# A change to a kernel

A Trainium2 kernel in raw Bass. Each change is traced through the code before it is run; then its result is given, and at the end why.

## The inputs

From the reference program:

~~~python
D_MODEL = 1024
BATCH = 1
SEQ = 256
DEPTH = 2
N_MIXERS = 2
N_A_LAYERS = (DEPTH + N_MIXERS - 1) // N_MIXERS
N_B_LAYERS = DEPTH // N_MIXERS
ATTN_HEAD_DIM = 128
ATTN_HEADS = D_MODEL // ATTN_HEAD_DIM
MOBA_BLOCK = 256
MOBA_TOPK = 3
Q_CHUNK = 128
ROPE_THETA = 10000.0
SSM_EXPAND = 2
SSM_D_INNER = SSM_EXPAND * D_MODEL
SSM_HEAD_DIM = 64
SSM_HEADS = SSM_D_INNER // SSM_HEAD_DIM
SSM_GROUPS = 8
SSM_HEADS_PER_GROUP = SSM_HEADS // SSM_GROUPS
SSM_STATE = 128
SSM_CONV = 4
SSM_CHUNK = 128
SSM_CONV_DIM = SSM_D_INNER + 2 * SSM_GROUPS * SSM_STATE
SSM_IN_DIM = SSM_D_INNER + SSM_CONV_DIM + SSM_HEADS
D_FF = 2816
EPS = 1e-6
DEPTH_2 = 1
HG_HEADS = 8
HG_DK = 128
HG_DV = D_MODEL // HG_HEADS
HG_CHUNK = 64
RET_HEADS = 8
RET_DV = D_MODEL // RET_HEADS
RET_DK = RET_DV // 2
RET_CHUNK = 128
ROPE_BASE = 10000.0
HG_Q = HG_HEADS * HG_DK
HG_V = HG_HEADS * HG_DV
RET_Q = RET_HEADS * RET_DK
RET_V = RET_HEADS * RET_DV
D_IN = sum(SPLITS)
_drawn_inputs = setup_inputs
def setup_inputs(seed=0):
    out = dict(first_inputs(seed))
    for name, value in second_inputs(seed + 1).items():
        if name != "x":
            out[name + "_2"] = value
    return out
def setup_inputs(seed=0):
    import zlib
    import numpy as np
    out = dict(_drawn_inputs(seed))
    spreads = {}
    factors = {'attn_q_norm': 4.641,
     'attn_k_norm': 5.414,
     'ssm_conv_b': 3.041,
     'norm_g_2': 6.492,
     'b_ada_2': 6.115,
     'hg_lb_logits_2': 8.0,
     'hg_norm_g_2': 8.0,
     'ret_norm_g_2': 8.0}
    for name, (base, spread) in spreads.items():
        noise = np.random.default_rng([zlib.crc32(name.encode()), seed]).standard_normal(out[name].shape)
        drawn = base * np.exp(spread * noise) if base else spread * noise
        out[name] = __import__('jax').numpy.asarray(drawn.astype(out[name].dtype))
    for name, factor in factors.items():
        out[name] = (out[name] * factor).astype(out[name].dtype)
    return out
~~~

## The kernel

This version passes the check below. Parts that the changes do not touch are left out, as marked.

~~~python
from contextlib import ExitStack
import numpy as np
import concourse.bass as bass
from concourse import mybir
F32 = mybir.dt.float32
R32 = mybir.dt.float32r
I32 = mybir.dt.int32
U32 = mybir.dt.uint32
ALU = mybir.AluOpType
ACT = mybir.ActivationFunctionType
X_AXIS = mybir.AxisListType.X
P = 128
SEQ = 256
TT = SEQ // P
D = 1024
KD = D // P
FF = 2816
FC = 256
NFC = FF // FC
EPS = 1e-6
HEADS = 8
HD = 128
SCALE = HD ** -0.5
# ... lines 24 to 27 left out
SH = 32
HPG = SH // GROUPS
# ... lines 30 to 35 left out
HG_C = 64
LEVELS = 6
RH = 8
RDK = 64
# ... lines 40 to 81 left out
    keep = np.broadcast_to((np.arange(SEQ) % HG_C != 0) * 1.0, (P, SEQ))
# ... lines 83 to 98 left out
FFNS = ("ffn1_0", "ffn2_0", "ffn1_1", "ffn2_1")
FIRST_UNIT, UNITS = {}, 0
# ... lines 101 to 105 left out
def build(nc, w, out):
    with ExitStack() as ctx:
        sems = {}
        def sem(name):
            if name not in sems:
                sems[name] = ctx.enter_context(nc.semaphore(name))
            return sems[name]
        counts = {}
        def in_order(engine, name):
            def order(*instructions):
                for i in instructions:
                    i.then_inc(sem(name), 1)
                counts[name] = counts.get(name, 0) + len(instructions)
                engine.wait_ge(sem(name), counts[name])
            return order
        top = [-(-nc.sbuf_base // 64) * 64]
        def at(offset, name, shape, dt=F32):
# ... lines 123 to 126 left out
        def keep(name, shape, dt=F32):
            t, top[0] = at(top[0], name, shape, dt)
            return t
# ... lines 130 to 137 left out
        hT_hi, hT_lo = hT[:, :, 0, :], hT[:, :, 1, :]
# ... lines 139 to 149 left out
        sumsq = keep("sumsq", [P, 2, TT])
        meansq = keep("meansq", [P, TT])
        rstd = keep("rstd", [P, TT])
        half_rstd_and_use = keep("half_rstd_and_use", [P, TT + 1])
        half_rstd, table_use = half_rstd_and_use[:, 0:TT], half_rstd_and_use[:, TT:TT + 1]
        neg_half = keep("neg_half", [P, 2 * SH])
        gate2 = keep("gate2", [P, D])
# ... lines 157 to 162 stand in the diff
            a, n = FIRST[name]
            return const1[:, a:a + n]
        ident, ones = c1("ident"), c1("ones")
# ... lines 166 to 177 left out
        xn = norm("xn", [P, TT, D])
        ffn, _ = region(WORK + 7 * 8192)
        hidT = ffn("hidT", [P, 2, SEQ])
        hidT_parts = ((hidT_hi, hidT_lo), (ffn("odd_hidT_hi", [P, 2, SEQ], R32), ffn("odd_hidT_lo", [P, 2, SEQ], R32)))
# ... lines 182 to 188 left out
        late, _ = region(late_start)
# ... lines 190 to 221 left out
        xT = r("xT", [P, 2, 4, SEQ])
# ... lines 223 to 239 left out
        for zone in ("exp", "pair", "query", "key", "sum", "value", "ret_qk", "ret_v", "out_gate"):
            second[zone] = r_end[0]
            r_end[0] += 8192
        second["att"] = ffn_tiles
        def zoned(zone, name, shape, dt=F32, offset=0):
# ... lines 245 to 250 stand in the diff
        hg_q = zoned("query", "hg_q", [P, HEADS, SEQ])
        hg_k = zoned("key", "hg_k", [P, HEADS, SEQ])
        hg_b = zoned("sum", "hg_b", [P, HEADS, SEQ])
        hg_v = zoned("value", "hg_v", [P, TT, D])
        hg_joint = zoned("att", "hg_joint", [P, HEADS * TT, 2 * HG_C])
# ... lines 256 to 280 left out
        lb_top = r("lb_top", [P, HEADS])
        lb_e = r("lb_e", [P, 2, HEADS])
        hg_last = r("hg_last", [P, HEADS, SEQ // HG_C])
# ... lines 284 to 290 stand in the diff
        def halves_of(name, k0, n0, width=512):
            src = w[name][0].rearrange("(k p) n -> p k n", p=P)
# ... lines 293 to 301 left out
        def split_hi(act, unit, step=0, per=0):
# ... lines 303 to 306 left out
            if unit >= SLOTS:
                act.wait_ge(sem("unit_used"), n - (SLOTS - 1))
# ... lines 309 to 311 left out
            act.activation(to, src, ACT.Copy).then_inc(sem("hi_ready"), 1)
        def split_lo(dve, unit, step=0, per=0):
            if unit >= UNITS:
                return
            n, slot, _ = place(unit, step, per)
            dve.wait_ge(sem("hi_ready"), n + 1)
            to, src, hi = w_lo[:, slot, :], raw[:, slot, :], w_hi[:, slot, :]
            if unit == FIRST_UNIT["ssm_dt"]:
                to = step_weights(w_hi, slot)[:, :, SH:2 * SH]
                src, hi = (step_weights(part, slot)[:, :, 0:SH] for part in (raw, w_hi))
            dve.tensor_tensor(to, src, hi.bitcast(F32), ALU.subtract).then_inc(sem("lo_ready"), 1)
# ... lines 323 to 340 left out
        def linear_unit(pe, unit, k0, tiles, a_hi, a_lo, banks, ready=None):
# ... lines 342 to 357 left out
            m.then_inc(sem("unit_used"), 1)
# ... lines 359 to 368 left out
                m.then_inc(sem("unit_used" if t else first_done), 1)
        def turned_chunk(pe, unit, banks, ready=None, between=None):
            for j in range(2):
                hi, lo = use_unit(pe, unit + j)
# ... lines 373 to 389 left out
                m.then_inc(sem("unit_used"), 1)
# ... lines 391 to 395 left out
        def joint_chunk(pe, unit, banks, ready=None):
            for j in range(2):
                hi, lo = use_unit(pe, unit + j)
# ... lines 399 to 405 left out
                for kk in range(4):
                    k = 4 * j + kk
                    for c, b in enumerate(banks):
                        m = pe.matmul(psum[:, b, 0:SEQ], lo[:, kk, c * P:(c + 1) * P], hT_hi[:, k, :], start=False,
# ... lines 410 to 426 stand in the diff
                act.activation(xn[:, t, cs], x[:, t, cs], ACT.Square, scale=D ** -0.5, accum_out=sumsq[:, h, t:t + 1])\
                   .then_inc(sem("sumsq"), 1)
# ... lines 429 to 438 stand in the diff
                squares(act, n)
# ... lines 440 to 451 stand in the diff
        def rstd_count(n, t=0):
# ... lines 453 to 465 stand in the diff
            order(pool.tensor_scalar(meansq[:, :], sumsq[:, 0, :], 1.0, EPS, ALU.mult, ALU.add))
            pool.wait_ge(sem("sumsq"), 4 * (n + 1))
            order(pool.tensor_tensor(meansq[:, :], meansq[:, :], sumsq[:, 1, :], ALU.add))
            pool.tensor_tensor(rstd[:, :], meansq[:, :], neg_half[:, 0:TT], ALU.pow).then_inc(sem("rstd"), 1)
        def ffn_norm_pool(pool, n):
# ... lines 471 to 482 stand in the diff
                for unit in early:
                    split_lo(dve, unit)
                if not all_first:
                    hT_lo_tiles(dve, n, gain, range(4, KD))
            for unit in late:
# ... lines 488 to 500 stand in the diff
                return
            for k in range(KD):
                for t in range(TT):
                    if k % 4 == 0:
                        if n:
                            pe.wait_ge(sem("x_added"), 4 * (n - 1) + 2 * (k // 4) + t + 1)
                        else:
                            pe.wait_ge(sem("x_in"), 16 * TT)
                    m = pe.transpose(turned_x(n, k)[:, t * P:(t + 1) * P],
# ... lines 510 to 515 stand in the diff
            return u0, u0 + 2, u0 + 4, u0 + 3 * TAIL - 2
        def ffn_sp(sp, f, names, layer):
            first, second_, loop, last = ffn_units(f)
# ... lines 519 to 552 left out
        def ffn_pe(pe, f, n, before_last=None):
            done = NFC * FFNS.index(f)
            first, second_, loop, last = ffn_units(f)
            def gate_and_up(u, c, parity, step=0, per=0, ready=False):
                banks = pair_banks(parity)
                for j in range(2):
                    n_, slot, _ = place(u + j, step, per)
                    hi, lo = (part[:, slot, :].rearrange("p (k n) -> p k n", k=4) for part in (w_hi, w_lo))
# ... lines 561 to 567 left out
                            pe.wait_ge(sem("hT_hi"), KD * n + k + 1)
# ... lines 569 to 584 left out
                    m.then_inc(sem("unit_used"), 1)
            def banks_free(c):
                pe.wait_ge(sem("ffn_hid"), done + c - 1)
            def down(u, c, parity, step=0, per=0, start=False):
                n_, slot, _ = place(u, step, per)
                pe.wait_ge(sem("lo_ready"), n_ + 1)
                pe.wait_ge(sem("ffn_hidT"), done + c + 1)
                hi, lo = (part[:, slot, :].rearrange("p (k n) -> p k n", k=2) for part in (w_hi, w_lo))
                for k in range(2):
                    for t in range(TT):
                        a, b = (part[:, k, t * P:(t + 1) * P] for part in hidT_parts[parity])
                        for h in range(2):
                            to, cs = psum[:, 4 + 2 * t + h, :], slice(512 * h, 512 * h + 512)
                            pe.matmul(to, a, hi[:, k, cs], start=start and k == 0, stop=False)
                            pe.matmul(to, a, lo[:, k, cs], start=False, stop=False)
                            m = pe.matmul(to, b, hi[:, k, cs], start=False, stop=False)
                m.then_inc(sem("unit_used"), 1)
            def last_down(u, c):
# ... lines 603 to 618 stand in the diff
            gate_and_up(loop, 2, 0)
# ... lines 620 to 630 left out
            gate_and_up(last, TAIL, TAIL % 2)
            down(last + 2, TAIL - 2, TAIL % 2)
            down(last + 3, TAIL - 1, (TAIL - 1) % 2)
            if before_last:
# ... lines 635 to 641 stand in the diff
                act.wait_ge(sem("unit_used"), place(u + 1, step, per)[0] + 1)
                act.wait_ge(sem("ffn_hid"), done + c)
                for t in range(TT):
                    act.activation(silu_g[:, t, :], psum[:, pair_banks(parity)[t], 0:FC], ACT.Silu,
                                   scale=rstd[:, t:t + 1]).then_inc(sem("ffn_silu"), 1)
            def hidden_hi(c, parity):
                act.wait_ge(sem("ffn_turned"), len(BLOCKS) * (done + c + 1))
                act.activation(hidT_parts[parity][0][:, :, :], hidT[:, :, :], ACT.Copy).then_inc(sem("ffn_hidT_hi"), 1)
            split_hi(act, first + SLOTS)
            act.wait_ge(sem("rstd"), rstd_count(n))
            silu(first, 0, 0)
            split_hi(act, first + 1 + SLOTS)
            split_hi(act, second_ + SLOTS)
            hidden_hi(0, 0)
            silu(second_, 1, 1)
            split_hi(act, second_ + 1 + SLOTS)
            def chunk(u, c, parity, step=0, per=0):
                split_hi(act, u + SLOTS, step, per)
                hidden_hi(c - 1, 1 - parity)
                silu(u, c, parity, step, per)
                split_hi(act, u + 1 + SLOTS, step, per)
                split_hi(act, u + 2 + SLOTS, step, per)
            with act.Fori(0, TAIL // 2 - 1) as s:
                for i in range(2):
                    chunk(loop + 3 * i, 2 * s + 2 + i, i, s, 6)
            split_hi(act, last + SLOTS)
# ... lines 668 to 673 stand in the diff
            split_hi(act, last + 3 + SLOTS)
        def ffn_dve(dve, f, before_last=None, ada=None):
            done = NFC * FFNS.index(f)
            first, second_, loop, last = ffn_units(f)
            def times_gate(c, parity):
                dve.wait_ge(sem("ffn_silu"), TT * (done + c + 1))
                dve.wait_ge(sem("ffn_turned"), len(BLOCKS) * (done + c))
# ... lines 681 to 683 left out
            def turn(c):
                dve.wait_ge(sem("ffn_hid"), done + c + 1)
                dve.wait_ge(sem("ffn_hidT"), done + c)
# ... lines 687 to 691 left out
            def hidden_lo(c, parity):
                dve.wait_ge(sem("ffn_hidT_hi"), done + c + 1)
                hi, lo = hidT_parts[parity]
# ... lines 695 to 726 left out
            split_lo(dve, last + 1 + SLOTS)
            hidden_lo(TAIL, TAIL % 2)
            split_lo(dve, last + 2 + SLOTS)
# ... lines 730 to 744 stand in the diff
        def load_rows(engine, names, landed):
# ... lines 746 to 752 left out
        def start_pool(pool):
            pool.memset(neg_half[:, :], -0.5).then_inc(sem("neg_half"), 1)
            pool.wait_ge(sem("neg_half"), 1)
# ... lines 756 to 783 left out
        ADA_PIECES = 3
        ADA_ORDER = [(k, piece) for k in range(KD) for piece in range(ADA_PIECES)]
# ... lines 786 to 793 left out
                    pool.wait_ge(sem("ada"), ADA_PIECES * (k - 1))
# ... lines 795 to 800 left out
                dve.wait_ge(sem("ada"), ADA_PIECES * (k - 1) + piece + 1)
# ... lines 802 to 804 left out
                                     ALU.mult, ALU.add).then_inc(sem("ada"), 1)
# ... lines 806 to 853 left out
        def start_dve(dve):
# ... lines 855 to 859 left out
            def first_lo(k):
# ... lines 861 to 865 left out
                part = dve.tensor_tensor(w_lo[:, 0, cs], raw[:, 0, cs], w_hi[:, 0, cs].bitcast(F32), ALU.subtract)
                if k == 3:
                    part.then_inc(sem("lo_ready"), 1)
# ... lines 869 to 878 left out
        def rope_tables_dve(dve):
            dve.wait_ge(sem("trig"), 1)
            sin, cos = trig[:, 0, :, :], trig[:, 1, :, :]
            for g, name in enumerate(("q", "k")):
                for part, half, table, sign, h in (("cos", 0, cos, 1.0, 0), ("cos", 1, cos, 1.0, 1),
                                                   ("sin", 0, sin, -1.0, 1), ("sin", 1, sin, 1.0, 0)):
                    gain = gains[:, g:g + 1, h * HALF:(h + 1) * HALF].broadcast_to([P, TT, HALF])
                    dve.scalar_tensor_tensor(rope_c[name, part][:, :, half, :], table, sign, gain, ALU.mult, ALU.mult)\
# ... lines 887 to 912 stand in the diff
            return ap.rearrange("p t (h d) -> p t h d", d=HD)
        QKV_COLUMNS = (0, D, 512, D + 512, 2 * D, 2 * D + 512)
# ... lines 915 to 933 left out
        def attn_pe(pe):
# ... lines 935 to 945 left out
            def wo_tile(j, k, ts=range(TT), high=True, low=True):
                n = BY_ROWS[j][1]
                pe.wait_ge(sem("lo_ready" if low else "hi_ready"), u + j + 1)
                hi, lo = (part[:, (u + j) % SLOTS, :].rearrange("p (k n) -> p k n", k=4) for part in (w_hi, w_lo))
# ... lines 950 to 960 left out
                    m.then_inc(sem("unit_used" if t else "out_part"), 1)
# ... lines 962 to 1014 left out
            act.wait_ge(sem("rstd"), rstd_count(1))
# ... lines 1016 to 1020 left out
                    act.wait_ge(sem("unit_used"), u + i + 1)
# ... lines 1022 to 1066 left out
                act.wait_ge(sem("bias"), h + 1)
# ... lines 1068 to 1117 left out
            dve.wait_ge(sem("unit_used"), u + 3)
# ... lines 1119 to 1121 left out
                    dve.wait_ge(sem("unit_used"), u + 4)
# ... lines 1123 to 1161 left out
                   .then_inc(sem("bias"), 1)
# ... lines 1163 to 1182 left out
                dve.wait_ge(sem("unit_used"), u + units * (h + 1))
# ... lines 1184 to 1186 left out
        def add_half(dve, h, banks, ts=range(TT)):
            cs = slice(512 * h, 512 * h + 512)
            for t in ts:
                dve.tensor_tensor(x[:, t, cs], psum[:, banks[t], :], x[:, t, cs], ALU.add).then_inc(sem("x_added"), 1)
# ... lines 1191 to 1205 left out
        def ssm_sp(sp):
# ... lines 1207 to 1213 left out
            for i, (h, q) in enumerate(OUT_UNITS):
                u = FIRST_UNIT["ssm_out"] + i
                load_unit(sp, u, [(raw_unit(u % SLOTS)[:, k:k + 2, :], src)
# ... lines 1217 to 1224 stand in the diff
                slot = FIRST_UNIT["ssm_dt"] % SLOTS
                for k in range(KD):
                    m = pe.matmul(psum[:, 6, :], w_hi[:, slot, 2 * SH * k:2 * SH * k + P], hT[:, k, :, :], start=k == 0,
                                  stop=k == KD - 1)
                m.then_inc(sem("unit_used"), 1)
            def turn_steps():
                pe.wait_ge(sem("head_rows"), 1)
                pe.wait_ge(sem("step_parts"), 1)
                for t in range(TT):
                    for part in range(2):
                        at_ = part * SEQ + t * P
                        m = pe.matmul(psum[:, 7, (3 + t) * SH:(4 + t) * SH], step_rows[:, at_:at_ + P], fold[:, :],
                                      start=part == 0, stop=part == 1)
                m.then_inc(sem("dt_turned"), 1)
            for c in range(CHUNKS):
                if c == DT_CHUNK:
# ... lines 1241 to 1246 stand in the diff
                if 1 <= c <= X_CHUNKS:
                    ssm_turn(pe, c - 1)
# ... lines 1249 to 1258 left out
            def z_unit(j):
# ... lines 1260 to 1264 left out
                hi, lo = use_unit(pe, FIRST_UNIT["ssm_z"] + j)
# ... lines 1266 to 1272 left out
                m.then_inc(sem("unit_used"), 1)
# ... lines 1274 to 1345 left out
                act.wait_ge(sem("unit_used"), FIRST_UNIT["ssm_z"] + 2 * q + 2)
# ... lines 1347 to 1359 left out
                    act.wait_ge(sem("unit_used"), FIRST_UNIT["ssm_dt"] + 1)
# ... lines 1361 to 1375 left out
                act.wait_ge(sem("unit_used"), u + 2)
# ... lines 1377 to 1522 left out
            group_rstd(2)
            group_rstd(3)
# ... lines 1525 to 1533 stand in the diff
            def differences(i):
                g, t = divmod(i, TT)
# ... lines 1536 to 1538 left out
                for hh in range(HPG):
                    h = HPG * g + hh
                    dve.scalar_tensor_tensor(cum(i)[:, hh, :], cum(i)[:, hh, :],
                                             per_token["a_sum"][:, t, h:h + 1], c1("causal_t"),
                                             ALU.subtract, ALU.add).then_inc(sem("ssm_diff"), 1)
# ... lines 1544 to 1657 left out
            dve.wait_ge(sem("unit_used"), u + 6)
# ... lines 1659 to 1662 left out
                    dve.wait_ge(sem("unit_used"), u + 8)
# ... lines 1664 to 1670 left out
        NT = len(TURNED)
# ... lines 1672 to 1678 left out
        def second_sp(sp):
# ... lines 1680 to 1687 left out
            sp.dma_start(out[0, 0:P, :], xn[:, 0, :]).then_inc(sem("stored"), 16)
            sp.wait_ge(sem("final_1"), 1)
            sp.dma_start(out[0, P:SEQ, D // 2:D], xn[:, 1, D // 2:D]).then_inc(sem("stored"), 16)
# ... lines 1691 to 1697 stand in the diff
                for k in range(4 * half, 4 * half + 4):
# ... lines 1699 to 1706 left out
            for i in range(TICKS):
# ... lines 1708 to 1710 left out
                hi, lo = use_unit(pe, u + 2 * NT + i)
# ... lines 1712 to 1721 left out
                m.then_inc(sem("unit_used"), 1)
# ... lines 1723 to 1734 left out
        def first_rows_of_out2(pe, unit, n, turn_m):
            hi, lo = use_unit(pe, unit)
# ... lines 1737 to 1752 left out
            m.then_inc(sem("unit_used"), 1)
# ... lines 1754 to 1764 left out
                    m.then_inc(sem("unit_used" if t and cs.stop == 512 else "down_part"), 1)
# ... lines 1766 to 1772 left out
        def second_pe_tick(pe, i):
# ... lines 1774 to 1826 left out
            if i == RET_SCORES:
                pe.wait_ge(sem("ret_T"), 4)
                for n in range(RH * TT):
                    j, odd, t = n // 4, n // 2 % 2, n % 2
                    rows, ts = slice(odd * RDK, (odd + 1) * RDK), slice(t * P, (t + 1) * P)
                    at_ = j % 2 * SEQ + t * P
# ... lines 1833 to 1867 left out
        def second_act(act):
# ... lines 1869 to 1890 stand in the diff
                n0, b = CHUNKS2[c], pair_banks(c)[0]
                src = psum[:, b:b + 2, :]
                cs = slice(n0 % D, n0 % D + 512)
                if n0 < HG_Z:
                    act.activation(hg_v[:, :, cs], src, ACT.Copy).then_inc(sem("in2_out"), 1)
                elif n0 < RQ:
                    act.activation(gate_a[:, :, cs], src, ACT.Silu).then_inc(sem("in2_out"), 1)
                elif n0 < RV:
                    act.activation(ret_qk[:, :, (n0 - RQ) // 512, :], src, ACT.Copy).then_inc(sem("in2_out"), 1)
                elif n0 < RZ:
                    act.activation(ret_v[:, :, cs], src, ACT.Copy).then_inc(sem("in2_out"), 1)
# ... lines 1902 to 1909 left out
            for c in range(NT):
                split_hi(act, u + 2 * c + SLOTS)
                act.wait_ge(sem("unit_used"), u + 2 * c + 2)
                act.activation(joint_out(c), joint_half(c, 1), ACT.Copy).then_inc(sem("in2_low"), 1)
# ... lines 1914 to 1939 left out
                act.wait_ge(sem("rstd"), rstd_count(7, t))
# ... lines 1941 to 2056 left out
            last_norm_pool(pool)
        def last_norm_pool(pool):
# ... lines 2059 to 2065 stand in the diff
            pool.wait_ge(sem("last_squares"), LAST_PIECES)
            pool.tensor_tensor(rstd[:, 1:2], last_ms[:, LAST_PIECES:LAST_PIECES + 1], neg_half[:, 0:1], ALU.pow)\
                .then_inc(sem("rstd"), 1)
        def across_tokens(row):
            return row.unsqueeze(1).broadcast_to([P, TT, row.shape[1]])
        def head_rstd_pool(pool, a):
            pool.wait_ge(sem("head_ss"), TT * (a + 1))
            order = in_order(pool, "gpsimd_order")
            order(pool.tensor_scalar(head_ms[:, a, :], head_ss[:, a, :], 1.0 / HD, EPS, ALU.mult, ALU.add))
            pool.tensor_tensor(head_rstd[:, a, :], head_ms[:, a, :], neg_half[:, 0:TT * HEADS], ALU.pow)\
                .then_inc(sem("head_rstd"), 1)
# ... lines 2077 to 2102 stand in the diff
            order(dve.tensor_scalar(lb_rest[:, :], lb[:, :], -1.0, 1.0, ALU.mult, ALU.add))
            u = FIRST_UNIT["in2"]
            for c in range(NT):
                split_lo(dve, u + 2 * c + SLOTS)
# ... lines 2107 to 2124 left out
                    dve.tensor_tensor_scan(hg_b[:, h, :], c2("keep"), hg_b[:, h, :], 0.0, ALU.mult, ALU.add)\
# ... lines 2126 to 2142 left out
            for n, (t, a, width) in enumerate(LAST):
                cs = slice(a, a + width)
                if t:
                    if n == len(LAST) - 1:
                        dve.wait_ge(sem("unit_used"), FIRST_UNIT["out2"] + 4)
                    elif a == 0:
                        dve.wait_ge(sem("unit_used"), FIRST_UNIT["out2"] + 3)
                    else:
                        dve.wait_ge(sem("down_part"), 3 * len(FFNS) + n)
                else:
                    dve.wait_ge(sem("down_part"), 3 * len(FFNS) + 1 + a // 512)
                bank = LAST_BANKS[n - 3] if n >= 3 else pair_banks(a // 512)[t]
                order(dve.tensor_tensor(scaled[:, t, cs], psum[:, bank, 0:width], gate2[:, cs], ALU.mult))
                dve.tensor_tensor(x[:, t, cs], scaled[:, t, cs], x[:, t, cs], ALU.add).then_inc(sem("x_added"), 1)
                if n == 1:
                    dve.wait_ge(sem("gain_in"), 32)
                    dve.wait_ge(sem("x_added"), 4 * 6 + 2)
                    for i in range(TT):
# ... lines 2161 to 2167 stand in the diff
                    if n > 3:
                        dve.wait_ge(sem("last_squares"), n - 3)
                    dve.tensor_tensor_reduce(scaled[:, t, cs], x[:, t, cs], x[:, t, cs], 1.0 / D, last_ms[:, n - 3:n - 2],
                                             ALU.mult, ALU.add, last_ms[:, n - 2:n - 1]).then_inc(sem("last_squares"), 1)
            cs = HALVES[1]
            for t in range(TT):
                dve.wait_ge(sem("rstd"), rstd_count(7, t))
                dve.scalar_tensor_tensor(xn[:, t, cs], x[:, t, cs], rstd[:, t:t + 1], gain_row[:, cs],
# ... lines 2176 to 2181 stand in the diff
            n = 2 * (CHUNKS2[c] >= GB) + CHUNKS2[c] % D // 512
            to = (gate_b if n >= 2 else gate_a)[:, :, 512 * (n % 2):512 * (n % 2 + 1)]
# ... lines 2184 to 2187 left out
        def lo_of_m(dve, half):
            for k in range(4 * half, 4 * half + 4):
                dve.wait_ge(sem("mT_hi"), (k | 1) + 1)
                dve.tensor_tensor(mT_lo[:, k, :], psum[:, 4 + k // 2, (k % 2) * SEQ:(k % 2 + 1) * SEQ],
                                  mT_hi[:, k, :].bitcast(F32), ALU.subtract).then_inc(sem("mT"), 1)
# ... lines 2193 to 2298 left out
        def _(act):
            start_act(act)
            ffn_act(act, "ffn1_0", 0)
            attn_act(act)
            norm_act(act, 2, ("ffn2_norm", 0), True, FIRST_UNIT["ffn2_0"] - 1 + SLOTS)
# ... lines 2304 to 2310 stand in the diff
            ffn_act(act, "ffn2_1", 5)
            second_act(act)
        @block.vector
        def _(dve):
            start_dve(dve)
            ffn_dve(dve, "ffn1_0", before_last=other_vectors_dve)
            attn_dve(dve)
# ... lines 2318 to 2324 stand in the diff
            second_dve(dve)
        @block.tensor
# ... lines 2327 to 2357 left out
~~~

## The check

Each version is built for the chip and then run in the instruction-level simulator with its race detector on. The run must end, and the outputs must be finite and agree with the reference within bounds. A version can fail by a data race, a semaphore race, a deadlock, NaN or inf, wrong values, a read of memory that it has not written, or a refusal by the build. The simulator fills memory that was never written with NaN and refuses most reads of bytes that still belong to an earlier tile.

## Change 1, to the kernel above

~~~diff
--- before.py
+++ after.py
@@ -157,6 +157,8 @@
         mod_cols = keep("mod_cols", [P, 16])
         gain2 = keep("gain2", [P, KD])
         silu_c = keep("silu_c", [P, KD])
+        last_ms = keep("last_ms", [P, 4])
+        ones_r = keep("ones_r", [P, P], R32)
         WORK = -(-top[0] // 128) * 128
         psum = ctx.enter_context(nc.psum_tensor("psum", [P, 8, 512], F32))
         def c1(name):
@@ -245,6 +247,8 @@
             return at(second[zone] + offset, name, shape, dt)[0]
         ada_in = zoned("pair", "ada_in", [P, 2, 3 * D])
         ada = zoned("sum", "ada", [P, 3 * D], offset=12 * D)
+        ada_hi = zoned("pair", "ada_hi", [P, D], R32)
+        ada_lo = zoned("pair", "ada_lo", [P, D], R32, offset=4 * D)
         h_tmp = zoned("pair", "h_tmp", [P, KD, SEQ])
         hg_exp = zoned("exp", "hg_exp", [P, HEADS, SEQ])
         hg_pair = zoned("pair", "hg_pair", [P, HEADS, SEQ])
@@ -284,7 +288,6 @@
         head_ss = r("head_ss", [P, 2, TT * HEADS])
         head_ms = r("head_ms", [P, 2, TT * HEADS])
         head_rstd = r("head_rstd", [P, 2, TT * HEADS])
-        last_ms = r("last_ms", [P, 4])
         def c2(name):
             a, n = SECOND[name]
             return const2[:, a:a + n]
@@ -410,17 +413,19 @@
                                       stop=k == KD - 1, skip_group_check=True)
                 m.then_inc(sem("unit_used"), 1)
         def turned_x_bank(n, k):
-            banks = {0: (2, 3, 4, 6, 7), 2: (4, 5, 6, 7, 2), 4: (2, 7, 4, 6, 5), 5: (2, 3, 4, 5, 6), 6: (2, 5, 4, 6, 7)}.get(n, (2, 3, 4, 6, 5))
+            banks = {0: (2, 3, 4, 6, 7), 2: (4, 5, 6, 7, 2), 4: (4, 5, 6, 7), 5: (2, 3, 4, 5, 6), 6: (2, 5, 4, 6, 7)}.get(n, (2, 3, 4, 6, 5))
+            if len(banks) == 4:
+                return banks[k // 2]
             return banks[k if k < 2 else k // 2 + 1]
         def turned_x(n, k):
-            at_ = (k % 2) * SEQ if k >= 2 else 0
+            at_ = (k % 2) * SEQ if k >= 2 or n == 4 else 0
             return psum[:, turned_x_bank(n, k), at_:at_ + SEQ]
-        def last_of_bank(k):
-            return k if k < 2 else k | 1
+        def last_of_bank(n, k):
+            return k if k < 2 and n != 4 else k | 1
         def squares(act, n, parts=((0, 0), (0, 1), (1, 0), (1, 1))):
             for h, t in parts:
                 if n:
-                    act.wait_ge(sem("x_added"), 4 * (n - 1) + 2 * h + t + 1)
+                    act.wait_ge(sem("x_added"), 4 * (n - 1) + (2 * t + h if n in BY_TILE else 2 * h + t) + 1)
                 else:
                     act.wait_ge(sem("x_in"), 16 * TT)
                 cs = slice(512 * h, 512 * (h + 1))
@@ -429,10 +434,10 @@
         HALVES = (slice(0, D // 2), slice(D // 2, D))
         def norm_act(act, n, gain, deferred, late_unit=UNITS):
             if not deferred:
-                squares(act, n)
-                act.wait_ge(sem("rstd"), rstd_count(n, 0))
-                for cs in HALVES:
-                    act.activation(xn[:, 0, cs], x[:, 0, cs], ACT.Copy, scale=rstd[:, 0:1]).then_inc(sem("xn_0"), 1)
+                squares(act, n, [(0, 0), (1, 0), (0, 1)])
+                for t, cs in ((0, HALVES[0]), (0, HALVES[1]), (1, HALVES[1])):
+                    act.wait_ge(sem("rstd"), rstd_count(n, t))
+                    act.activation(xn[:, t, cs], x[:, t, cs], ACT.Copy, scale=rstd[:, t:t + 1]).then_inc(sem("xn_act"), 1)
             if gain:
                 hT_hi_tiles(act, n, gain, range(KD))
             if deferred:
@@ -440,12 +445,12 @@
             split_hi(act, late_unit)
         def hT_hi_tiles(act, n, gain, ks):
             for k in ks:
-                act.wait_ge(sem("xT"), KD * n + last_of_bank(k) + 1)
+                act.wait_ge(sem("xT"), KD * n + last_of_bank(n, k) + 1)
                 act.activation(hT_hi[:, k, :], turned_x(n, k), ACT.Copy, scale=col(gain[0], gain[1] + k))\
                    .then_inc(sem("hT_hi"), 1)
         def hT_lo_tiles(dve, n, gain, ks):
             for k in ks:
-                dve.wait_ge(sem("hT_hi"), KD * n + last_of_bank(k) + 1)
+                dve.wait_ge(sem("hT_hi"), KD * n + last_of_bank(n, k) + 1)
                 dve.scalar_tensor_tensor(hT_lo[:, k, :], turned_x(n, k), col(gain[0], gain[1] + k),
                                          hT_hi[:, k, :].bitcast(F32), ALU.mult, ALU.subtract).then_inc(sem("hT"), 1)
         BY_TILE = (4, 6)
@@ -453,13 +458,16 @@
             return n + sum(m < n for m in BY_TILE) + t + 1
         def tokenwise_norm_pool(pool, n):
             order = in_order(pool, "gpsimd_order")
-            pool.wait_ge(sem("sumsq"), 4 * n + 2)
-            order(pool.tensor_scalar(meansq[:, :], sumsq[:, 0, :], 1.0, EPS, ALU.mult, ALU.add))
-            for t in range(TT):
-                ts = slice(t, t + 1)
-                pool.wait_ge(sem("sumsq"), 4 * n + 2 + t + 1)
-                order(pool.tensor_tensor(meansq[:, ts], meansq[:, ts], sumsq[:, 1, ts], ALU.add))
-                pool.tensor_tensor(rstd[:, ts], meansq[:, ts], neg_half[:, ts], ALU.pow).then_inc(sem("rstd"), 1)
+            done = 4 * n
+            pool.wait_ge(sem("sumsq"), done + 1)
+            order(pool.tensor_scalar(meansq[:, 0:1], sumsq[:, 0, 0:1], 1.0, EPS, ALU.mult, ALU.add))
+            pool.wait_ge(sem("sumsq"), done + 2)
+            order(pool.tensor_tensor(meansq[:, 0:1], meansq[:, 0:1], sumsq[:, 1, 0:1], ALU.add))
+            pool.tensor_tensor(rstd[:, 0:1], meansq[:, 0:1], neg_half[:, 0:1], ALU.pow).then_inc(sem("rstd"), 1)
+            pool.wait_ge(sem("sumsq"), done + 3)
+            pool.tensor_scalar(meansq[:, 1:2], sumsq[:, 0, 1:2], 1.0, EPS, ALU.mult, ALU.add).then_inc(sem("last_low"), 1)
+            pool.wait_ge(sem("sumsq"), done + 4)
+            pool.tensor_tensor(rstd[:, 1:2], last_ms[:, 0:1], neg_half[:, 0:1], ALU.pow).then_inc(sem("rstd"), 1)
         def norm_pool(pool, n):
             order = in_order(pool, "gpsimd_order")
             pool.wait_ge(sem("sumsq"), 4 * n + 2)
@@ -471,12 +479,18 @@
             norm_pool(pool, n)
             pool.wait_ge(sem("rstd"), rstd_count(n))
             pool.tensor_scalar(half_rstd[:, :], rstd[:, :], 0.5, 0.0, ALU.mult, ALU.add).then_inc(sem("half_rstd"), 1)
+        def last_squares_dve(dve, n):
+            dve.wait_ge(sem("x_added"), 4 * n)
+            dve.wait_ge(sem("last_low"), BY_TILE.index(n) + 1)
+            last = x[:, 1, HALVES[1]]
+            dve.tensor_tensor_reduce(xn[:, 1, HALVES[1]], last, last, 1.0 / D, meansq[:, 1:2], ALU.mult, ALU.add,
+                                     last_ms[:, 0:1]).then_inc(sem("sumsq"), 1)
         def norm_dve(dve, n, gain, deferred, units=()):
             early, late = units[:-1], units[-1:]
             if not deferred:
                 dve.wait_ge(sem("rstd"), rstd_count(n, 1))
-                for cs in HALVES:
-                    dve.tensor_scalar(xn[:, 1, cs], x[:, 1, cs], rstd[:, 1:2], None, ALU.mult).then_inc(sem("xn_1"), 1)
+                cs = HALVES[0]
+                dve.tensor_scalar(xn[:, 1, cs], x[:, 1, cs], rstd[:, 1:2], None, ALU.mult).then_inc(sem("xn_dve"), 1)
             if gain:
                 all_first = n in (2, 3, 5)
                 hT_lo_tiles(dve, n, gain, range(KD if all_first else 4))
@@ -488,13 +502,16 @@
                 split_lo(dve, unit)
         def second_and_third(stage):
             return FIRST_UNIT[stage] + 1, FIRST_UNIT[stage] + 2
-        def norm_pe(pe, n, deferred, xn_before=0):
+        def norm_pe(pe, n, deferred, ts=range(TT)):
             if not deferred:
                 pe.wait_ge(sem("x_added"), 4 * n)
-                for t in range(TT):
+                i = BY_TILE.index(n)
+                for t in ts:
                     for k in range(KD):
-                        if k % 4 == 0:
-                            pe.wait_ge(sem(f"xn_{t}"), xn_before + k // 4 + 1)
+                        if k == 0 and t:
+                            pe.wait_ge(sem("xn_dve"), i + 1)
+                        elif k % 4 == 0:
+                            pe.wait_ge(sem("xn_act"), 3 * i + (3 if t else k // 4 + 1))
                         m = pe.transpose(turned_x(n, k)[:, t * P:(t + 1) * P], xn[:, t, k * P:(k + 1) * P], ident)
                         if t:
                             m.then_inc(sem("xT"), 1)
@@ -510,6 +527,11 @@
                                      x[:, t, k * P:(k + 1) * P], ident)
                 m.then_inc(sem("xT"), 1)
         TAIL = NFC - 1
+        TOKENWISE = ("ffn1_1", "ffn2_1")
+        def last_parts(f):
+            if f in TOKENWISE:
+                return [(t, h) for t in range(TT) for h in range(2)]
+            return [(t, h) for h in range(2) for t in range(TT)]
         BLOCKS = [(a, b) for b in range(P // 32) for a in range(P // 32)]
         def ffn_units(f):
             u0 = FIRST_UNIT[f]
@@ -603,16 +625,14 @@
                 hi, lo = (part[:, u % SLOTS, :].rearrange("p (k n) -> p k n", k=2) for part in (w_hi, w_lo))
                 pe.wait_ge(sem("lo_ready"), u + 1)
                 pe.wait_ge(sem("ffn_hidT"), done + c + 1)
-                for h in range(2):
-                    cs = slice(512 * h, 512 * h + 512)
-                    for t in range(TT):
-                        for k in range(2):
-                            to = psum[:, 4 + 2 * t + h, :]
-                            a, b = (part[:, k, t * P:(t + 1) * P] for part in hidT_parts[c % 2])
-                            pe.matmul(to, a, hi[:, k, cs], start=False, stop=False)
-                            pe.matmul(to, a, lo[:, k, cs], start=False, stop=False)
-                            m = pe.matmul(to, b, hi[:, k, cs], start=False, stop=k == 1)
-                        m.then_inc(sem("unit_used" if h and t else "down_part"), 1)
+                for part, (t, h) in enumerate(last_parts(f)):
+                    to, cs = psum[:, 4 + 2 * t + h, :], slice(512 * h, 512 * h + 512)
+                    for k in range(2):
+                        a, b = (both[:, k, t * P:(t + 1) * P] for both in hidT_parts[c % 2])
+                        pe.matmul(to, a, hi[:, k, cs], start=False, stop=False)
+                        pe.matmul(to, a, lo[:, k, cs], start=False, stop=False)
+                        m = pe.matmul(to, b, hi[:, k, cs], start=False, stop=k == 1)
+                    m.then_inc(sem("unit_used" if part == 3 else "down_part"), 1)
             gate_and_up(first, 0, 0, ready=True)
             gate_and_up(second_, 1, 1)
             banks_free(2)
@@ -635,7 +655,7 @@
                 pe.wait_ge(sem("ffn_hid"), done + NFC)
                 before_last(pe)
             last_down(last + 4, TAIL)
-        def ffn_act(act, f, n):
+        def ffn_act(act, f, n, before_last=None):
             done = NFC * FFNS.index(f)
             first, second_, loop, last = ffn_units(f)
             def silu(u, c, parity, step=0, per=0):
@@ -668,6 +688,8 @@
             hidden_hi(TAIL - 1, (TAIL - 1) % 2)
             silu(last, TAIL, TAIL % 2)
             split_hi(act, last + 1 + SLOTS)
+            if before_last:
+                before_last(act)
             act.wait_ge(sem("unit_used"), last + 3)
             hidden_hi(TAIL, TAIL % 2)
             split_hi(act, last + 2 + SLOTS)
@@ -730,15 +752,14 @@
             if before_last:
                 before_last(dve)
             dve.wait_ge(sem("half_rstd"), FFNS.index(f) + 1)
-            for h in range(2):
+            for part, (t, h) in enumerate(last_parts(f)):
                 cs = slice(512 * h, 512 * h + 512)
-                for t in range(TT):
-                    if h and t:
-                        dve.wait_ge(sem("unit_used"), last + 5)
-                    else:
-                        dve.wait_ge(sem("down_part"), 3 * FFNS.index(f) + 2 * h + t + 1)
-                    dve.scalar_tensor_tensor(x[:, t, cs], psum[:, 4 + 2 * t + h, :], half_rstd[:, t:t + 1], x[:, t, cs],
-                                             ALU.mult, ALU.add).then_inc(sem("x_added"), 1)
+                if part == 3:
+                    dve.wait_ge(sem("unit_used"), last + 5)
+                else:
+                    dve.wait_ge(sem("down_part"), 3 * FFNS.index(f) + part + 1)
+                dve.scalar_tensor_tensor(x[:, t, cs], psum[:, 4 + 2 * t + h, :], half_rstd[:, t:t + 1], x[:, t, cs],
+                                         ALU.mult, ALU.add).then_inc(sem("x_added"), 1)
         def start_sp(sp):
             for t in range(TT):
                 sp.dma_start(x[:, t, :], w["x"][0, t * P:(t + 1) * P, :]).then_inc(sem("x_in"), 16)
@@ -887,26 +908,36 @@
                        .then_inc(sem("rope_tables"), 1)
         def gate2_pe(pe):
             pe.wait_ge(sem("ada"), ADA_PIECES * KD)
+            pe.wait_ge(sem("ada_parts"), 3)
             for h in range(2):
-                m = pe.matmul(psum[:, h, :], ones, ada[:, 2 * D + 512 * h:2 * D + 512 * (h + 1)],
-                              start=True, stop=True)
+                cs = slice(512 * h, 512 * (h + 1))
+                pe.matmul(psum[:, 2 + h, :], ones_r[:, :], ada_hi[:, cs], start=True, stop=False)
+                m = pe.matmul(psum[:, 2 + h, :], ones_r[:, :], ada_lo[:, cs], start=False, stop=True)
             m.then_inc(sem("mod_ready"), 1)
+        def gate2_parts_act(act):
+            act.activation(ones_r[:, :], ones, ACT.Copy).then_inc(sem("ada_parts"), 1)
+            act.wait_ge(sem("ada"), ADA_PIECES * KD)
+            act.activation(ada_hi[:, :], ada[:, 2 * D:3 * D], ACT.Copy).then_inc(sem("ada_parts"), 1)
+        def gate2_parts_dve(dve):
+            dve.wait_ge(sem("ada_parts"), 2)
+            dve.tensor_tensor(ada_lo[:, :], ada[:, 2 * D:3 * D], ada_hi[:, :].bitcast(F32), ALU.subtract)\
+               .then_inc(sem("ada_parts"), 1)
         def gate2_dve(dve):
             dve.wait_ge(sem("mod_ready"), 1)
-            dve.tensor_copy(gate2[:, :].rearrange("p (a n) -> p a n", a=2), psum[:, 0:2, :])\
+            dve.tensor_copy(gate2[:, :].rearrange("p (a n) -> p a n", a=2), psum[:, 2:4, :])\
                .then_inc(sem("mod_read"), 1)
         MOD_TILE = P // 4
         def mod_pe(pe):
             for j in range(2 * KD):
                 for g in range(0, P, MOD_TILE):
-                    m = pe.matmul(psum[g:g + MOD_TILE, 3, j * MOD_TILE:(j + 1) * MOD_TILE],
+                    m = pe.matmul(psum[g:g + MOD_TILE, 0, j * MOD_TILE:(j + 1) * MOD_TILE],
                                   ada[:, j * P + g:j * P + g + MOD_TILE], ones[:, 0:MOD_TILE], start=True, stop=True)
             m.then_inc(sem("mod_ready"), 1)
         def mod_dve(dve):
             dve.wait_ge(sem("mod_ready"), 2)
-            dve.tensor_copy(mod_cols[:, :], psum[:, 3, :].rearrange("p (j n) -> p j n", n=MOD_TILE)[:, :, 0])\
+            dve.tensor_copy(mod_cols[:, :], psum[:, 0, :].rearrange("p (j n) -> p j n", n=MOD_TILE)[:, :, 0])\
                .then_inc(sem("mod_read"), 1)
-            dve.wait_ge(sem("mod_read"), 2)
+            dve.wait_ge(sem("mod_read"), 1)
             dve.scalar_tensor_tensor(gain2[:, :], mod_cols[:, KD:2 * KD], 1.0, col("norm_g_2", 0, KD),
                                      ALU.add, ALU.mult).then_inc(sem("gain2"), 1)
         def heads(ap):
@@ -1217,8 +1248,9 @@
                                   for k, src in halves_of("ssm_w_out", 4 * q, 512 * h)])
         def ssm_pe(pe):
             gate2_pe(pe)
+            norm_pe(pe, 4, False, (0,))
             mod_pe(pe)
-            norm_pe(pe, 4, False)
+            norm_pe(pe, 4, False, (1,))
             pe.wait_ge(sem("mod_read"), 1)
             def step_sizes():
                 use_unit(pe, FIRST_UNIT["ssm_dt"])
@@ -1241,6 +1273,8 @@
                     step_sizes()
                 if c >= 2:
                     pe.wait_ge(sem("conv_out"), 4 * (c - 1))
+                elif c:
+                    pe.wait_ge(sem("mod_read"), 2)
                 b = 2 * (c % 2)
                 turned_chunk(pe, xbc_unit(c), (b, b + 1), ("hT", KD * 4) if c == 0 else None,
                              turn_steps if c == DT_CHUNK else None)
@@ -1525,9 +1559,15 @@
         def by_channel(ap):
             return ap.unsqueeze(2).broadcast_to([P, HPG, SP])
         def ssm_dve(dve):
+            last_squares_dve(dve, 4)
+            norm_dve(dve, 4, None, False)
+            mod_dve(dve)
+            early, late = second_and_third("ssm_xbc")
+            hT_lo_tiles(dve, 4, ("mix_norm", KD), range(4))
+            split_lo(dve, early)
+            hT_lo_tiles(dve, 4, ("mix_norm", KD), range(4, KD))
+            split_lo(dve, late)
             gate2_dve(dve)
-            mod_dve(dve)
-            norm_dve(dve, 4, ("mix_norm", KD), False, second_and_third("ssm_xbc"))
             order = in_order(dve, "vector_order")
             raw_, a, b, s, p, e = (per_token[n][:, :, :] for n in ("dt_raw", "dt_a", "dt_b", "dt_s", "dt_p", "dt_exp"))
             across = lambda ap: ap.unsqueeze(1).broadcast_to([P, TT, SH])
@@ -1691,7 +1731,7 @@
             sp.wait_ge(sem("stored"), 16 * (TT + 1))
         def second_pe(pe):
             keep_busy(pe, BUSY_BEFORE_XN)
-            norm_pe(pe, 6, False, TT)
+            norm_pe(pe, 6, False)
             u = FIRST_UNIT["in2"]
             def turn_m(half):
                 pe.wait_ge(sem("m"), half + 1)
@@ -1869,22 +1909,26 @@
             norm_act(act, 6, None, False)
             act.wait_ge(sem("gain2"), 1)
             def modulated(k):
-                act.wait_ge(sem("xT"), 6 * KD + last_of_bank(k) + 1)
+                act.wait_ge(sem("xT"), 6 * KD + last_of_bank(6, k) + 1)
                 act.activation(h_tmp[:, k, :], turned_x(6, k), ACT.Identity, bias=mod_cols[:, k:k + 1],
                                scale=gain2[:, k:k + 1]).then_inc(sem("h_act"), 1)
             def hi_of_h(k):
-                act.wait_ge(sem("h_act" if k & 2 else "h_dve"), 2 * (k // 4) + k % 2 + 1)
+                act.wait_ge(sem("h_act"), 2 * (k // 4) + k % 2 + 1)
                 act.activation(hT_hi[:, k, :], h_tmp[:, k, :], ACT.Copy).then_inc(sem("hT_hi"), 1)
+            def hi_at_once(k):
+                act.wait_ge(sem("xT"), 6 * KD + last_of_bank(6, k) + 1)
+                act.activation(hT_hi[:, k, :], turned_x(6, k), ACT.Identity, bias=mod_cols[:, k:k + 1],
+                               scale=gain2[:, k:k + 1]).then_inc(sem("hT_hi"), 1)
             for k in (0, 4):
-                hi_of_h(k)
+                hi_at_once(k)
+                hi_at_once(k + 1)
                 modulated(k + 2)
-                hi_of_h(k + 1)
                 modulated(k + 3)
                 hi_of_h(k + 2)
                 hi_of_h(k + 3)
             split_hi(act, FIRST_UNIT["in2"] - 1 + SLOTS)
-            act.wait_ge(sem("lb_diff"), 2)
-            act.activation(lb_e[:, :, :], lb_e[:, :, :], ACT.Exp).then_inc(sem("lb_e"), 1)
+            act.wait_ge(sem("lb_parts"), 2)
+            act.activation(lb_e[:, :, :], lb_e[:, :, :], ACT.Exp).then_inc(sem("lb_parts"), 1)
             u = FIRST_UNIT["in2"]
             def leave(c):
                 act.wait_ge(sem("unit_used"), u + 2 * c + 2)
@@ -2059,7 +2103,7 @@
             order = in_order(pool, "gpsimd_order")
             pool.wait_ge(sem("sumsq"), 4 * 7 + 2)
             pool.tensor_scalar(meansq[:, :], sumsq[:, 0, :], 1.0, EPS, ALU.mult, ALU.add).then_inc(sem("last_low"), 1)
-            pool.wait_ge(sem("last_low"), 1)
+            pool.wait_ge(sem("last_low"), len(BY_TILE) + 1)
             pool.wait_ge(sem("sumsq"), 4 * 7 + 3)
             order(pool.tensor_tensor(meansq[:, 0:1], meansq[:, 0:1], sumsq[:, 1, 0:1], ALU.add))
             pool.tensor_tensor(rstd[:, 0:1], meansq[:, 0:1], neg_half[:, 0:1], ALU.pow).then_inc(sem("rstd"), 1)
@@ -2077,26 +2121,24 @@
         def second_dve(dve):
             l0, l1 = col("hg_lb_logits_2", 0, HEADS), col("hg_lb_logits_2", HEADS, HEADS)
             order = in_order(dve, "vector_order")
+            early, late = second_and_third("in2")
+            last_squares_dve(dve, 6)
             order(dve.tensor_tensor(lb_top[:, :], l0, l1, ALU.max))
             for n, l in enumerate((l0, l1)):
-                dve.tensor_tensor(lb_e[:, n, :], l, lb_top[:, :], ALU.subtract).then_inc(sem("lb_diff"), 1)
-            early, late = second_and_third("in2")
+                dve.tensor_tensor(lb_e[:, n, :], l, lb_top[:, :], ALU.subtract).then_inc(sem("lb_parts"), 1)
             norm_dve(dve, 6, None, False)
             def modulated(k):
-                dve.wait_ge(sem("xT"), 6 * KD + last_of_bank(k) + 1)
+                dve.wait_ge(sem("xT"), 6 * KD + last_of_bank(6, k) + 1)
                 dve.tensor_scalar(h_tmp[:, k, :], turned_x(6, k), gain2[:, k:k + 1], mod_cols[:, k:k + 1],
                                   ALU.mult, ALU.add).then_inc(sem("h_dve"), 1)
-            modulated(0)
-            modulated(1)
             for k in range(KD):
-                if k == 2:
-                    modulated(4)
-                    modulated(5)
+                if k % 4 < 2:
+                    modulated(k)
                 if k == 4:
                     split_lo(dve, early)
                 second_dve_lo(dve, k)
             split_lo(dve, late)
-            dve.wait_ge(sem("lb_e"), 1)
+            dve.wait_ge(sem("lb_parts"), 3)
             order(dve.tensor_tensor(lb_top[:, :], lb_e[:, 0, :], lb_e[:, 1, :], ALU.add))
             order(dve.reciprocal(lb_rest[:, :], lb_top[:, :]))
             order(dve.tensor_tensor(lb[:, :], lb_e[:, 0, :], lb_rest[:, :], ALU.mult))
@@ -2161,7 +2203,7 @@
                         dve.tensor_tensor(scaled[:, i, cs], x[:, i, cs], gain_row[:, cs], ALU.mult)\
                            .then_inc(sem("gained_x"), 1)
                 if n == 2:
-                    dve.wait_ge(sem("last_low"), 1)
+                    dve.wait_ge(sem("last_low"), len(BY_TILE) + 1)
                     order(dve.tensor_copy(last_ms[:, 0:1], meansq[:, 1:2]))
                 if n >= 3:
                     dve.wait_ge(sem("x_added"), 4 * 6 + n + 1)
@@ -2176,6 +2218,8 @@
                                          ALU.mult, ALU.mult).then_inc(sem("final_1" if t else "final_0"), 1)
         def second_dve_lo(dve, k):
             dve.wait_ge(sem("hT_hi"), 6 * KD + k + 1)
+            if k % 4 < 2:
+                dve.wait_ge(sem("h_dve"), 2 * (k // 4) + k % 2 + 1)
             dve.tensor_tensor(hT_lo[:, k, :], h_tmp[:, k, :], hT_hi[:, k, :].bitcast(F32), ALU.subtract)\
                .then_inc(sem("hT"), 1)
         def gate(dve, c):
@@ -2304,7 +2348,7 @@
             silu_c_act(act)
             ffn_act(act, "ffn2_0", 2)
             norm_act(act, 3, ("ffn1_norm", KD), True, FIRST_UNIT["ffn1_1"] - 1 + SLOTS)
-            ffn_act(act, "ffn1_1", 3)
+            ffn_act(act, "ffn1_1", 3, gate2_parts_act)
             ssm_act(act)
             norm_act(act, 5, ("ffn2_norm", KD), True, FIRST_UNIT["ffn2_1"] - 1 + SLOTS)
             second_loads(act)
@@ -2318,7 +2362,7 @@
             norm_dve(dve, 2, ("ffn2_norm", 0), True, second_and_third("ffn2_0"))
             ffn_dve(dve, "ffn2_0", ada=ADA_ORDER[0:len(ADA_ORDER) // 2])
             norm_dve(dve, 3, ("ffn1_norm", KD), True, second_and_third("ffn1_1"))
-            ffn_dve(dve, "ffn1_1", ada=ADA_ORDER[len(ADA_ORDER) // 2:])
+            ffn_dve(dve, "ffn1_1", before_last=gate2_parts_dve, ada=ADA_ORDER[len(ADA_ORDER) // 2:])
             ssm_dve(dve)
             norm_dve(dve, 5, ("ffn2_norm", KD), True, second_and_third("ffn2_1")[1:])
             ffn_dve(dve, "ffn2_1")
~~~

### Trace

1. The hunks, in order.
   - `last_ms` moves to `keep`; `ones_r` (512 bytes per partition) is new.
   - `ada_hi` and `ada_lo` are new in zone "pair", at bytes 0 and 4096.
   - Norm 4 transposes go to banks 4 to 7, two k per bank; `last_of_bank` takes n.
   - `squares` uses tile order for n in (4, 6). `norm_act` does three squares and three xn pieces, on `xn_act`.
   - `tokenwise_norm_pool` becomes three ACT parts plus one DVE part (`last_squares_dve`), with `last_low`.
   - `norm_pe` takes `ts` and waits on `xn_act` and `xn_dve`.
   - `last_down` and the `x_added` loop follow `last_parts(f)`.
   - `gate2_pe` uses hi/lo parts into banks 2 and 3; `mod_pe` uses bank 0; `ada_parts` is new.
   - `ssm_pe` and `ssm_dve` are reordered, with a new `mod_read` 2 wait at c = 1.
   - `second_act` gains `hi_at_once`; `second_dve` runs `modulated(k)` inside its loop; `lb_parts` replaces two semaphores.

2. Can `sumsq` be met by the wrong increment, now that two engines raise it? For n = 4, ACT gives 17, 18, 19. DVE gives 20 only after `last_low` 1, which Pool raises after `wait_ge(sem("sumsq"), done + 3)` = 19. For n = 6, `last_low` is 2; the final norm waits for 3. The order is fixed.

3. The statistics. Pool writes `meansq[:, 1:2]` as the low half plus EPS. DVE adds the upper half from that start value into `last_ms[:, 0:1]`. Pool reads it after `done + 4`. The scratch `xn[:, 1, HALVES[1]]` is rewritten by ACT only after `rstd` for t = 1, hence after the reduce. DVE's write of `xn[:, 1, HALVES[0]]` likewise follows ACT's square there. No race.

4. Residual order. For ffn1_1 the adds are (0,0), (0,1), (1,0), (1,1), giving `x_added` 13 to 16. `squares` waits 12 + 2t + h + 1, the same numbering. For n = 6 they are 21 to 24. In `last_down`, parts 0 to 2 raise `down_part` and part 3 raises `unit_used`; the DVE waits use the same `part`. These agree.

5. `xn_act` for i = 0: PE waits 1, 2 for t = 0, `xn_dve` 1 for t = 1 and k = 0, then 3 at k = 4. For i = 1 they are 4, 5, 2 and 6. All are supplied.

6. Do ACT and DVE block each other in ffn1_1? ACT waits `ada` >= 24 before `hidden_hi(TAIL)`, and DVE's `hidden_lo(TAIL)` needs that. The lines from `split_lo(dve, last + 1 + SLOTS)` through `hidden_lo` up to `before_last` contain no ada work, so the ada pieces sit earlier, in lines left out. DVE's `ada_parts` wait of 2 comes after ACT has issued both copies. No cycle shows.

7. `ada_hi` and `ada_lo` cover the first 8 KiB of `ada_in`'s buffer 0 (12 KiB). Their first writer waits for all 24 pieces, the last readers of `ada_in`. `ada` starts 12 KiB into "sum" and is clear of them. Later `h_tmp` uses "pair" in the second mixer, after `gate2_pe`. Operands are R32 tiles written by ACT and DVE, as `w_hi` and `w_lo` are.

8. Banks at the start of ssm. Banks 0 to 3 held the last gate/up chunks; `last_down` waited for `ffn_hidT` done + 11, behind their readers. The transposes in 4 to 7 wait for `x_added` 16. `mod_dve` raises `mod_read` to 1 and `gate2_dve` to 2. Chunk 0 writes banks 0 and 1 after `mod_read` 1; chunk 1 writes 2 and 3 after 2. DVE reaches `gate2_dve` after its lo tiles and two `split_lo`; the hi of the late unit is in ACT lines left out. The old order also had that `split_lo` before the later DVE work, and nothing printed makes it need chunk 1.

9. Norm 4 reads: `last_of_bank(4, k)` is k | 1, so ACT reads a bank only once PE has finished both of its tiles, and DVE reads it only once ACT has read both. Closed by `dve.wait_ge(sem("hT_hi"), KD * n + last_of_bank(n, k) + 1)`.

10. Norm 6 banks are (2, 5, 4, 6, 7): k = 0 in bank 2, k = 1 in 5, k = 2, 3 in 4, k = 4, 5 in 6, k = 6, 7 in 7. Before the change, DVE's `modulated` read k = 0, 1, 4, 5 (banks 2, 5, 6) and ACT's read k = 2, 3, 6, 7 (banks 4, 7); ACT's `hi_of_h` read only `h_tmp`, so no bank had two readers.

11. After it, ACT's `hi_at_once(0)` waits `xT` 49 and reads `turned_x(6, 0)`, bank 2. DVE's `modulated(0)` also waits `xT` 49 and reads bank 2. Is there another edge? ACT's `hT_hi` is awaited by DVE only in `second_dve_lo(0)`, after `modulated(0)`. DVE's `h_dve` is awaited only by DVE itself; ACT's old wait on it is removed. `gain2` was raised long before, in `mod_dve`. So the two reads are unordered, and both are released by the same increment.

12. The next trips. k = 1, bank 5: DVE waits `hT_hi` 49 in `second_dve_lo(0)`, then reads bank 5 on `xT` 50; ACT goes straight to `hi_at_once(1)`. Unordered again. At k = 4, DVE's `second_dve_lo(3)` waited for `hT_hi` 52, after which ACT runs `hi_at_once(4)` and (5) on bank 6, with `modulated(4)` unordered against both.

13. Does a shared read matter? The Trainium skill's PSUM page says that ScalarE and VectorE on one bank and quadrant at once raise `PSUM_COLLISION`, reads against reads included, and that the readers mostly get wrong data. All 128 partitions are read by both. The printed passing waits (`k | 1` in `lo_of_m`, `last_of_bank`) keep these engines apart on shared banks.

14. Remaining places. `hT_hi` counts 49 to 56 still come in k order. `second_dve_lo` waits `h_dve` for its own write. `lb_parts` goes 1, 2 on DVE and 3 on ACT after a wait for 2. These close.

15. The fault found is the unordered pair of reads by ACT and DVE on banks 2, 5 and 6 in the second mixer. Everything before it appears ordered. The likely end is a bank-conflict report there; the remaining doubt is whether the detector counts two reads.

Verdict before the run: it fails with a data race (chance of passing: 35 in 100).

### Result

The version failed with a data race.

~~~text
PsumBankConflict: PSUM bank conflict (core 0): Activation READ(psum) and the earlier DVE READ(psum) both use PSUM bank 2, partitions 0-31, and nothing orders them: the earlier instruction is DVE instruction #1429 and engine Activation is only synchronized with DVE instructions through #1428.
Prior Instruction I-4733 : DVE TensorScalarPtr wait:S[xT]>=49 out=[dt.float32@h_tmp_141_set:[[2048, 128], [1, 256]]] in=[dt.float32@psum_set+1024:[[4096, 128], [1, 256]], dt.float32@gain2_68_set:[[8, 128], [1, 1]], dt.float32@mod_cols_67_set:[[16, 128], [1, 1]]] op0=AluOpType.mult reverse0=False op1=AluOpType.add reverse1=False apply_transpose=False is_tensor_scalar_addr=False is_scalar_tensor_tensor=False is_tensor_tensor_scan=False negate_second_output=False  update:S[h_dve]++1
Current Instruction I-2484 : ACT Activation wait:S[xT]>=49 out=[dt.float32r@hT_50_set:[[4096, 128], [1, 256]]] in=[dt.float32@psum_set+1024:[[4096, 128], [1, 256]], dt.float32@mod_cols_67_set:[[16, 128], [1, 1]], dt.float32@gain2_68_set:[[8, 128], [1, 1]], 0] func=ActivationFunctionType.Identity  update:S[hT_hi]++1
~~~

## Trying a fix

Steps 11 and 12 found this fault. The earlier instruction, DVE I-4733 raising `h_dve`, is `modulated(0)`. Activation I-2484, raising `hT_hi`, is `hi_at_once(0)`. Both wait only for `xT` 49 and read bank 2. Banks 5 and 6 need the same edge.

~~~diff
--- before.py
+++ after.py
@@ -2129,5 +2129,5 @@
             norm_dve(dve, 6, None, False)
             def modulated(k):
-                dve.wait_ge(sem("xT"), 6 * KD + last_of_bank(6, k) + 1)
+                dve.wait_ge(sem("hT_hi"), 6 * KD + last_of_bank(6, k) + 1)
                 dve.tensor_scalar(h_tmp[:, k, :], turned_x(6, k), gain2[:, k:k + 1], mod_cols[:, k:k + 1],
                                   ALU.mult, ALU.add).then_inc(sem("h_dve"), 1)
~~~

DVE now waits for `hT_hi` 49, 50, 54 and 54 at k = 0, 1, 4 and 5, so ACT has left bank 2, 5 or 6 first; ACT's own `xT` wait carries PE's writes over. Norm 4 already uses this order. ACT awaits no `h_dve` here, so no cycle shows. The counts of `lb_parts` and `last_low` add up; the remaining risk is a second fault in left-out lines, such as the first `in2` chunks. Chance of passing: 87 in 100.

The patched version passed the check.

The patched version passed in the simulator, which confirms that `hT_hi` can order DVE's reads behind ACT's without a deadlock; it was not run on a chip. The patch cures the fault. It gives up the overlap of the two engines' reads of banks 2, 5 and 6, and ACT's direct write of `hT_hi` stays. The doubt about the first `in2` chunks rested on left-out lines, and no second fault appeared. The printed code shows no other place to mend.

## Why change 1 failed

The deciding rule is in the Trainium skill's page on PSUM, and the first run agrees with it: ScalarE and VectorE may not access one bank and quadrant at once, reads included. By that page a chip whose reads overlap raises `PSUM_COLLISION` and mostly returns wrong data. Before the change, DVE alone read banks 2, 5 and 6, and ACT took those values from `h_tmp`, behind its wait on `h_dve`.

The trace in hindsight. Steps 10 to 13 decided it and hold. The result settles the doubt of step 15, "whether the detector counts two reads": it does. The conflicts of step 12 in banks 5 and 6 were never reported, since the run stopped at bank 2, but the same lines show them, and the patched version orders those reads too. Step 6 placed the ada pieces in left-out lines, step 7 took the last readers of `ada_in` from them, and step 8 leaned on unseen ACT lines and on the left-out `pair_banks` for banks 0 to 3.

To carry over. When a change lets two engines access the same quadrant of one PSUM bank, as when ScalarE here reads the tile directly instead of the SBUF copy that VectorE made from it, check that a semaphore orders the two accesses, even if both are reads. Waiting on the same TensorE increment does not order them against each other.
